# A change to a kernel

A Trainium2 kernel in raw Bass. Each change is traced through the code before it is run; then its result is given, and at the end why.

## The inputs

From the reference program:

~~~python
D_MODEL = 1024
BATCH = 1
SEQ = 512
DEPTH = 1
MEM_LEN = 256
RET_HEADS = 4
RET_HEAD_DIM = 128
RET_WIDTH = RET_HEADS * RET_HEAD_DIM
DIFF_HEADS = 4
DIFF_HALF_DIM = 64
DIFF_V_DIM = 2 * DIFF_HALF_DIM
DIFF_WIDTH = DIFF_HEADS * DIFF_V_DIM
MIX_WIDTH = RET_WIDTH + DIFF_WIDTH
IN_COLS = 4 * RET_WIDTH + 3 * DIFF_WIDTH
MEM_HEADS = 4
MEM_HEAD_DIM = D_MODEL // MEM_HEADS
D_FF = 2816
CHUNK = 128
Q_BLOCK = 128
EPS = 1e-6
NEG_BIG = -1e30
NEG_INF = -1e30
BIG = 1e30
NSA_HEADS = 16
NSA_GROUPS = 4
NSA_HPG = NSA_HEADS // NSA_GROUPS
NSA_DH = 64
NSA_SCALE = NSA_DH ** -0.5
CMP_BLOCK = 32
CMP_STRIDE = 16
CMP_HIDDEN = 128
SEL_BLOCK = 64
SEL_TOPK = 16
N_LOCAL_FORCED = 2
WINDOW = 512
SEL_QBLOCK = 32
WIN_QBLOCK = 128
ML_HEADS = 4
ML_DH = 128
ML_CHUNK = 64
CONV_WIDTH = 4
MEM_DH = 128
MEM_SCALE = MEM_DH ** -0.5
D_FF_2 = -(-8 * D_MODEL // (3 * 256)) * 256
N_BRANCH = 3
NSA_Q = NSA_HEADS * NSA_DH
NSA_KV = NSA_GROUPS * NSA_DH
ML_W = ML_HEADS * ML_DH
def setup_inputs(seed=0):
    out = dict(first_inputs(seed))
    for name, value in second_inputs(seed + 1).items():
        if name != "x":
            out[name + "_2"] = value
    return out
def setup_inputs(seed=0):
    import zlib
    import numpy as np
    out = dict(_drawn_inputs(seed))
    spreads = {}
    factors = {'norm_ffn1': 3.304,
     'ret_norm': 5.545,
     'diff_q_norm': 4.184,
     'diff_k_norm': 4.155,
     'diff_norm': 3.497,
     'norm_mem_q': 8.0,
     'norm_mem_kv': 8.0,
     'mem_q_norm': 8.0,
     'mem_k_norm': 8.0,
     'norm_ffn2': 6.054,
     'cmp_pe_k_2': 64.0,
     'ml_conv_b_2': 28.545,
     'g_mem_2': 5.377,
     'cmp_w1_k_2': 5.018,
     'cmp_w2_k_2': 5.064,
     'cmp_pe_v_2': 8.0,
     'ml_head_g_2': 8.0}
    for name, (base, spread) in spreads.items():
        noise = np.random.default_rng([zlib.crc32(name.encode()), seed]).standard_normal(out[name].shape)
        drawn = base * np.exp(spread * noise) if base else spread * noise
        out[name] = __import__('jax').numpy.asarray(drawn.astype(out[name].dtype))
    for name, factor in factors.items():
        out[name] = (out[name] * factor).astype(out[name].dtype)
    return out
~~~

## The kernel

This version passes the check below. Parts that the changes do not touch are left out, as marked.

~~~python
from contextlib import ExitStack, contextmanager
import numpy as np
import concourse.bass as bass
from concourse import mybir
F32 = mybir.dt.float32
F32R = mybir.dt.float32r
ACT = mybir.ActivationFunctionType
ALU = mybir.AluOpType
AX = mybir.AxisListType
P = 128
D = 1024
T = 512
M = 256
KD = D // P
TT = T // P
MT = M // P
FF = 2816
KF = FF // P
EPS = 1e-6
NEG = -1e30
HEADS = 4
CMP_L, CMP_S, CMP_N = 32, 16, 31
# ... lines 23 to 26 left out
RING = 4
# ... lines 28 to 31 left out
C_MQ, C_MK = 92, 94
# ... lines 33 to 37 left out
NPAR = C_PE + CMP_L
K_ID, K_ONE, K_BLK = 0, 128, 256
# ... lines 40 to 43 left out
K_CADD = 1536
# ... lines 45 to 59 left out
MIX = dict(products=36, splits=36, highs=36, free0=8, free1=8, free2=7, free3=2, free4=25, free5=25, free6=17, free7=9,
           strips=4, decays=4, scores=48, stats=17, spreads=16, sqs=16, rcp=16, rinv=16, normed=16, negmax=16, exps=32,
           dve=71, probs=16, turned=16, outs=8, gated=3, cats=4, hhis=KD, hlos=KD, plows=3, xs=8, squares=8, sums=8,
# ... lines 63 to 65 left out
KV1 = dict(products=16, pieces=2, free0=2, free1=2, free2=2, free3=2, free4=1, free5=1, free6=1, free7=1, sqs=1, rcp=1, rinv=1,
           turned=1, dve=2)
MEMA = dict(products=16, splits=16, highs=16, free0=4, free1=4, free2=4, free4=4, free5=4, free6=8, free7=4, stats=4,
            spreads=4, sqs=4, rcp=4, rinv=4, normed=4, scores=8, negmax=8, dve=20, probs=8, turned=8, outs=8, hhis=KD,
            hlos=KD, plows=3, xs=8, squares=8, sums=8, cleared=1)
NJ = 32
CMP = dict(products=4, splits=4, highs=4, free0=2, free1=2, dve=2, acts=2, stats=2, free3=2, turned=2, free6=2)
NP = NJ // 2
NSA = dict(products=4, splits=4, highs=4, free0=1, free1=1, free2=1, free3=1 + NP, heads=1, twins=1,
           scores=8 + NJ, free4=4 + NP, free5=4 + NP, cmps=4, exps=4 + NJ,
           dve=20 + NJ, probs=4 + NJ, turned=4 + NJ, free6=4 + NP, outs=2, free7=2)
GATES = dict(outs=1, free7=1, gates=1, acts=5, free2=1, dve=4, stats=2, free3=2, turned=1, free6=1)
SPREAD = dict(scores=8, free4=4, free5=4)
ML = dict(products=4, splits=4, highs=4, free0=2, free1=1, free2=1, heads=1, dve=15, convs=2, exps=4, scores=4, free4=2,
          free5=2, outs=1, turned=1, free6=1, free7=1, sqs=1, stats=1, free3=1, rcp=1, rinv=1, cats=1)
MEM2 = dict(products=3, splits=1, highs=1, free0=1, free1=1, free2=1, scores=4, free4=2, free5=2, negmax=4, exps=4,
            dve=4, probs=4, turned=4, free6=4, outs=1, free7=1)
# ... lines 83 to 89 stand in the diff
    (KF // 2, FFN_UP, [8] * 4), (1, FFN_DOWN, [k for k in CHUNKS for _ in range(KD)]),
]
def slots_used(panels):
    return panels if panels <= SLOTS else RING
def slot_loads(events):
# ... lines 95 to 97 left out
class Counts:
    def __init__(self):
        self.base = {**{f"free{b}": 1 for b in range(8)}, "cats": 1, "xs": 1}
        self.turn, self.events = None, {}
    def at(self, name, more=0):
        value = self.base.get(name, 0) + more
        if self.turn is not None and self.events.get(name, 0):
            value = self.turn * self.events[name] + value
        return value
    def past(self, events, turns=1):
        for name, k in events.items():
            self.base[name] = self.base.get(name, 0) + k * turns
        for slot, k in slot_loads(events):
            self.base[f"loads{slot}"] = self.base.get(f"loads{slot}", 0) + k * turns
# ... lines 112 to 119 left out
def build(nc, xT, memT, mem2T, par, con, tab, headtab, w8, w7, w4, gatew, cmpw1, cmpw2, outT):
    with ExitStack() as ctx:
# ... lines 122 to 127 left out
        bank = [ctx.enter_context(nc.psum_tensor(f"bank{b}", [P, 512], F32)) for b in range(8)]
        x = sb("x", KD, T)
        hhi, hlo = sbr("hhi", KD, T), sbr("hlo", KD, T)
        hid = sb("hid", KF, T)
# ... lines 132 to 138 left out
        params = sb("params", NPAR)
# ... lines 140 to 145 left out
        rinv = sb("rinv", T)
# ... lines 147 to 186 left out
        km = big8[:, 4:8, :]
        vm = memh[:, :, :].rearrange("p k m -> p (k m)").rearrange("p (t c) -> p t c", t=MT)
        gqk = lanes[:, 48:50]
# ... lines 190 to 193 left out
        ident, ones, blocks64 = consts[:, K_ID:K_ID + P], consts[:, K_ONE:K_ONE + P], consts[:, K_BLK:K_BLK + P]
        negmax, esum = lanes[:, 0:2], lanes[:, 4:8]
        negmax4, maxs4, vsum = lanes[:, 0:4], lanes[:, 20:24], lanes[:, 24:40]
        ms, root_ms = hp[:, 0:8], hp[:, 8:16]
# ... lines 198 to 217 left out
        products = sem("panel_products")
        stats = sem("sums_over_partitions")
        scores = sem("scores_made")
        turned = sem("probs_turned")
        outs = sem("attention_out")
        gates_made = sem("gates_made")
        rcp = sem("reciprocal_mean_square")
# ... lines 225 to 230 left out
        xs = sem("x_tiles")
# ... lines 232 to 237 left out
        dves = sem("vector_steps")
        rinvs = sem("inverse_rms")
        squares = sem("squares")
        sqs = sem("head_squares")
# ... lines 242 to 253 left out
        def _(sp):
            n = Counts()
            panel = {8: 0, 7: 0, 4: 0}
            source = {8: w8, 7: w7, 4: w4}
            before = RING
            for phase, (turns, events, ktiles) in enumerate(STREAM):
                c = slots_used(len(ktiles))
                per = {k: ktiles.count(k) for k in set(ktiles)}
                first = 0
# ... lines 263 to 269 stand in the diff
                            part = src[6 * h + w:6 * h + w + 2].rearrange("b p k c -> p b (k c)")
                            dst = slot[p % RING][:, 4 * h:4 * h + 4, :].rearrange("p (b k) c -> p b (k c)", b=2)
                            sp.dma_start(dst, part).then_inc(loaded[p % RING], 16)
                    before = RING
                    n.past(events)
                    continue
                if events is MEMA:
                    for p in range(16):
                        sp.wait_ge(products, n.at("products", p + 1 - RING))
                        src = w8[panel[8] + (6 * (p // 2) + 2 + p % 2 if p < 8 else 16 + p)]
                        sp.dma_start(slot[p % RING][:, :, :], src).then_inc(loaded[p % RING], 16)
                    panel[8] += 32
                    before = RING
                    n.past(events)
                    continue
                if events is MIX:
                    at = panel[8]
                    for p in range(36):
                        sp.wait_ge(products, n.at("products", p + 1 - RING))
                        dst, i, d = slot[p % RING][:, :, :], (p - 8) // 5, (p - 8) % 5
# ... lines 290 to 299 left out
                        sp.dma_start(dst, src).then_inc(loaded[p % RING], 16)
# ... lines 301 to 322 left out
            for k in range(KD):
                sp.wait_ge(xs, done + k + 1)
# ... lines 325 to 327 left out
        def _(pool):
# ... lines 329 to 335 left out
            def add_square(k, parity, width=T):
                pool.wait_ge(squares, n.at("squares", k + 1))
                pool.wait_ge(sums, n.at("sums", k))
                pool.tensor_tensor(ssum[:, 0:width], ssum[:, 0:width], sq[:, parity, 0:width],
                                   ALU.add).then_inc(sums, 1)
# ... lines 341 to 345 left out
            def split(nth, j, product=None, kt=KD, load=1):
                if product != "act":
                    pool.wait_ge(loaded[j], 16 * n.at(f"loads{j}", load))
                    pool.wait_ge(products, n.at("products", product))
                w, (high, low) = slot[j][:, 0:kt, :], (parts[nth % 2][:, c, 0:kt, :] for c in range(2))
                if product != "act":
                    pool.tensor_tensor(high, w, nought.unsqueeze(2).to_broadcast([P, KD, P]), ALU.add).then_inc(highs, 1)
                pool.wait_ge(highs, n.at("highs", nth + 1))
                pool.tensor_tensor(low, w, high.bitcast(F32), ALU.subtract).then_inc(splits, 1)
# ... lines 355 to 364 left out
            def ffn(memory=False):
# ... lines 366 to 375 left out
                for q in range(DOWN):
                    if q == 2:
                        cleared_before_turns()
                    split(q, q % RING, "act", CHUNKS[q // KD])
# ... lines 380 to 384 left out
            def out_product(events):
                cleared_before_turns()
                for q in range(KD):
                    split(q, q % RING, "act")
                    if q >= 2:
                        add_square(q - 2, q % 2)
                for k in range(KD - 2, KD):
                    add_square(k, k % 2)
                n.past(events)
            sum_tiles(0)
            n.past(SQUARES)
# ... lines 396 to 404 stand in the diff
            clear_sum(0)
            pool.wait_ge(cleared, n.at("cleared", 1))
            for p in range(30, 36):
                split(p, p % RING, "act")
                add_square(p - 30, p % 2)
            for k in range(KD - 2, KD):
# ... lines 411 to 418 stand in the diff
                                   ALU.subtract).then_inc(plows, 1)
            clear_sum(0)
            pool.wait_ge(cleared, n.at("cleared", 1))
            for p in range(10, 16):
                split(p, p % RING, "act")
# ... lines 424 to 426 left out
            n.past(MEMA)
# ... lines 428 to 433 left out
            for j in range(4):
                split(j, j, j - 1 if j >= 2 else 0)
# ... lines 436 to 458 left out
        def _(pe):
            n = Counts()
            def panel(j, out, moving, stationary_tokens=False, k0=0, ks_=KD, start=True, stop=True, load=1):
                pe.wait_ge(loaded[j], 16 * n.at(f"loads{j}", load))
# ... lines 463 to 499 left out
            def emptied(b, more=0):
                pe.wait_ge(free[b], n.at(f"free{b}", more))
# ... lines 502 to 531 left out
            def out_product(events):
                for m in range(KD):
                    if "xs" in events and m >= 2:
                        pe.wait_ge(xs, n.at("xs", m - 1))
# ... lines 536 to 547 left out
            def turn_probs(k, tile, source, p):
                pe.wait_ge(probs, n.at("probs", p))
                emptied(6, k)
                for b in range(tile):
                    mm = pe.transpose(bank[6][:, b * P:(b + 1) * P], source[:, b * P:(b + 1) * P], ident)
                mm.then_inc(turned, 1)
# ... lines 554 to 566 left out
            norm()
            n.past(NORM)
            ffn(True)
            def memory_pass(p):
                q, at = p % 4, 2 * (p // 4)
                pe.wait_ge(loaded[p % RING], 16 * n.at(f"loads{p % RING}", 2 + p // RING * 2))
                if p == 0:
                    pe.wait_ge(mems, n.at("mems"))
                for t in range(MT):
                    if q == 0:
                        emptied(at + t)
                    out = bank[at + t][:, :].rearrange("p (a c) -> p a c", a=4)
                    for j in range(2):
                        k = 2 * q + j
# ... lines 581 to 603 stand in the diff
                pe.wait_ge(splits, n.at("splits", p + 1))
                for t in range(TT):
                    tokens = slice(t * P, (t + 1) * P)
                    out = bank[banks[t]][:, :].rearrange("p (h c) -> p h c", h=HEADS)
                    if q == 0:
# ... lines 609 to 624 left out
            def dense(p, a, b):
                out, (high, low) = bank[(p - 8) % 3][:, :], (parts[p % 2][:, c, :, :] for c in range(2))
                if a == 0:
                    pe.wait_ge(splits, n.at("splits", p + 1))
                    if p >= 31:
                        pe.wait_ge(xs, n.at("xs", p - 30))
# ... lines 631 to 638 left out
            def column_sums(v, matrix=ones[:, 0:1]):
                w = matrix.shape[1]
                pe.wait_ge(sqs, n.at("sqs", v + 1))
# ... lines 642 to 647 left out
            def spread(v, w=1):
                pe.wait_ge(rinvs, n.at("rinv", v + 1))
# ... lines 650 to 677 left out
            def turn_row(i, row):
# ... lines 679 to 682 left out
                mm.then_inc(turned, 1)
# ... lines 684 to 805 left out
            last_tile(28, 7, 1)
            late(29, 0, 6, True)
            last_tile(29, 7, 1)
            last_tile(28, 3, 2).then_inc(products, 1)
            last_tile(29, 3, 2).then_inc(products, 1)
# ... lines 811 to 818 stand in the diff
                if a == 0:
                    pe.wait_ge(splits, n.at("splits", p + 1))
                    if p >= 10:
                        pe.wait_ge(xs, n.at("xs", p - 9))
                    else:
# ... lines 824 to 834 left out
            def query_sums(h):
                pe.wait_ge(sqs, n.at("sqs", h + 1))
# ... lines 837 to 851 left out
            def turn_pair(h, pair):
# ... lines 853 to 858 left out
                mm.then_inc(turned, 1)
# ... lines 860 to 976 left out
            mm.then_inc(turned, 1)
# ... lines 978 to 1003 left out
            mm.then_inc(turned, 1)
# ... lines 1005 to 1081 left out
            def normed_sum():
                pe.wait_ge(sqs, n.at("sqs"))
                stat(-1, ones, sqh[:, 0, :])
            def mlstm_turn(tails):
# ... lines 1086 to 1109 left out
                mm.then_inc(turned, 1)
# ... lines 1111 to 1151 left out
        def _(act):
            n = Counts()
            act.dma_start(params[:, :], par).then_inc(params_loaded, 16)
# ... lines 1155 to 1160 left out
            def square(k, parity, source, first=False):
                if not (first and k < 2):
                    act.wait_ge(sums, n.at("sums", k - 1))
                act.activation(sq[:, parity, 0:source.shape[1]], source, ACT.Square).then_inc(squares, 1)
            def root(k):
                act.wait_ge(rcp, n.at("rcp", k + 1))
                act.activation(rinv[:, :], var[:, :], ACT.Sqrt).then_inc(rinvs, 1)
            def head_square(k, half, source, read):
                act.wait_ge(stats, n.at("stats", read))
                act.activation(sqh[:, half, 0:source.shape[1]], source, ACT.Square).then_inc(sqs, 1)
            def copy(out, source, b, scale=1.0):
                act.activation(out, source, ACT.Copy, scale=scale).then_inc(free[b], 1)
            def high_part(nth, j, product, load=1, kt=KD):
                act.wait_ge(loaded[j], 16 * n.at(f"loads{j}", load))
                if product is not None:
                    act.wait_ge(products, n.at("products", product))
                act.activation(parts[nth % 2][:, 0, 0:kt, :], slot[j][:, 0:kt, :], ACT.Copy).then_inc(highs, 1)
            def out_product(source, written, count, events, square_of):
# ... lines 1179 to 1181 left out
                for k in range(KD):
                    act.activation(hhi[:, k, :], source[:, k, :], ACT.Copy).then_inc(hhis, 1)
# ... lines 1184 to 1189 left out
            def x_square(k):
                act.wait_ge(xs, n.at("xs", k + 1))
# ... lines 1192 to 1196 left out
            def norm(ffn=False):
# ... lines 1198 to 1201 left out
                for k in range(KD):
                    act.wait_ge(h32s, n.at("h32s", k + 1))
                    act.activation(hhi[:, k, :], h32[:, k, :], ACT.Copy).then_inc(hhis, 1)
                n.past(NORM)
            def ffn_up():
                for part in EARLY:
# ... lines 1208 to 1222 left out
                    for k in part[1]:
                        act.activation(stores[0][0][:, k, :], hid[:, k, :], ACT.Copy).then_inc(hhis, 1)
# ... lines 1225 to 1231 left out
            def ffn_down(square_of, memory=False):
                def hidden_highs(c, since=0, until=None):
                    k0 = sum(CHUNKS[:c])
                    for k in range(since, until or CHUNKS[c]):
                        act.activation(stores[c % 2][0][:, k, :], hid[:, k0 + k, :], ACT.Copy).then_inc(hhis, 1)
# ... lines 1237 to 1265 left out
            def exponential(k, width):
                act.wait_ge(negmaxs, n.at("negmax", k + 1))
                act.activation(ex[:, k % 3, 0:width], sc[:, k % 2, 0:width], ACT.Exp, bias=negmax[:, k % 2:k % 2 + 1],
                               accum_out=esum[:, k % 3:k % 3 + 1]).then_inc(exps, 1)
            def place_turned(k, i, blocks):
                act.wait_ge(turned, n.at("turned", k + 1))
                copy(PT[:, 0:blocks, i * P:(i + 1) * P],
                     bank[6][:, 0:blocks * P].rearrange("p (a b) -> p a b", a=blocks), 6)
            act.wait_ge(x_loaded, 16)
            for k in range(KD):
                square(k, k % 2, x[:, k, :], first=True)
            n.past(SQUARES)
# ... lines 1278 to 1307 stand in the diff
                act.activation(sqh[:, v % 2, :], bank[b][:, :], ACT.Square).then_inc(sqs, 1)
                copy(out, bank[b][:, :], b, gain)
            def head_root(v, w=1):
                act.wait_ge(rcp, n.at("rcp", v + 1))
                if w == 2:
                    act.activation(rinv[:, :].rearrange("p (a b) -> p a b", b=64),
                                   ms[:, 0:8].unsqueeze(2).to_broadcast([P, 8, 64]), ACT.Sqrt).then_inc(rinvs, 1)
                else:
                    act.activation(root_ms[:, 0:4], ms[:, 0:4], ACT.Sqrt).then_inc(rinvs, 1)
            def row_exponentials(i, row):
                act.wait_ge(negmaxs, n.at("negmax", 4 * i + row + 1))
                for m in range(2):
                    a, width = 2 * (row % 2) + m, (row + 1) * P
                    act.activation(exm[a][:, 0:width], scm[a][:, 0:width], ACT.Exp, bias=negmax4[:, a:a + 1],
                                   accum_out=esum[:, a:a + 1]).then_inc(exps, 1)
# ... lines 1323 to 1326 left out
            def high_tile(k):
                act.activation(hhi[:, k, :], hid[:, k, :], ACT.Copy).then_inc(hhis, 1)
# ... lines 1329 to 1396 left out
            head_squares(NORM_R[i], 7, hid[:, i, :], params[:, C_RET:C_RET + 1])
# ... lines 1398 to 1401 left out
            high_tile(3)
            for p in range(30, 36):
                high_part(p, p % RING, p - 1, load=1 + p // RING)
                x_square(p - 30)
            for k in range(KD - 2, KD):
# ... lines 1407 to 1412 stand in the diff
                    act.wait_ge(products, n.at("products", p + 1))
                    if c == 0 and h >= 1:
                        act.wait_ge(stats, n.at("stats", h))
                    made = act.activation(sqh[:, c, :], bank[c][:, :], ACT.Square)
                    if c == 1:
                        made.then_inc(sqs, 1)
                    copy((qs, ks)[h % 2][:, c, :], bank[c][:, :], c, gqk[:, c:c + 1])
                    dense_high(p + 2, 2)
                head_root(h)
            def memory_exponentials(h, pair):
                act.wait_ge(negmaxs, n.at("negmax", 2 * h + pair + 1))
                for s in range(2):
                    a = 2 * pair + s
                    made = act.activation(exm[a][:, 0:M], bank[4 + pair][:, s * M:(s + 1) * M], ACT.Exp,
                                          bias=negmax4[:, a:a + 1], accum_out=esum[:, a:a + 1])
                made.then_inc(free[4 + pair], 1)
            def place_pair(h, pair):
                act.wait_ge(turned, n.at("turned", 2 * h + pair + 1))
                copy(PT[:, 2 * (h % 2):2 * (h % 2) + 2, pair * M:(pair + 1) * M],
                     bank[6][:, :].rearrange("p (j n) -> p j n", j=MT), 6)
# ... lines 1433 to 1450 left out
            for c in range(2):
                act.wait_ge(outs, n.at("outs", 7 + c))
                act.activation(hhi[:, 6 + c, :], bank[(7, 2)[c]][:, :], ACT.Copy).then_inc(hhis, 1)
# ... lines 1454 to 1465 left out
            for k in range(KD):
                act.wait_ge(xs, n.at("xs", k + 1))
# ... lines 1468 to 1478 left out
            act.activation(lf[:, 3, :, :], lf[:, 3, :, :], ACT.Exp, scale=-1.0).then_inc(acts, 1)
# ... lines 1480 to 1487 left out
            act.activation(rows[0:4, 3, :], rows[0:4, 2, :], ACT.Exp, scale=-1.0).then_inc(acts, 1)
# ... lines 1489 to 1493 left out
            act.activation(pebias[:, 0:1], bank[3][:, bias_at:bias_at + 1], ACT.Copy).then_inc(acts, 1)
            act.wait_ge(acts, n.at("acts", 1))
            act.activation(hidk, bank[3][:, 0:all_n], ACT.Silu, bias=pebias[:, 0:1]).then_inc(free[3], 1)
            act.wait_ge(turned, n.at("turned", 1))
            act.activation(pebias[:, 1:2], bank[6][:, bias_at:bias_at + 1], ACT.Copy).then_inc(acts, 1)
# ... lines 1499 to 1508 left out
            with n.turns(act, GROUPS, NSA) as i:
# ... lines 1510 to 1518 left out
                def place_compressed(s):
                    act.wait_ge(turned, n.at("turned", s + 1))
# ... lines 1521 to 1533 left out
                for p in range(NP + 2):
                    if p >= 2:
                        for odd in range(2):
                            k, row, b = 2 * (p - 2) + odd, (p - 2) % 4, (6, 3)[odd]
                            act.wait_ge(turned, n.at("turned", 4 + k + 1))
                            copy(PTs[odd][:, 0:row + 1, row * P:(row + 1) * P],
                                 bank[b][:, 0:(row + 1) * P].rearrange("p (a b) -> p a b", a=row + 1), b)
                    if p < NP:
                        for k in (2 * p, 2 * p + 1):
                            b, width = 4 + k % 2, (p % 4 + 1) * P
                            act.wait_ge(free[b], n.at(f"free{b}", 4 + p + 1))
                            act.activation(exs[k % 4][:, 0:width], scs[k % 4][:, 0:width], ACT.Exp,
                                           bias=least[:, k % 4:k % 4 + 1], scale=-1.0,
                                           accum_out=esum[:, k % 4:k % 4 + 1]).then_inc(exps, 1)
# ... lines 1548 to 1560 left out
            with n.turns(act, HEADS, ML):
# ... lines 1562 to 1575 left out
                act.wait_ge(turned, n.at("turned", 1))
# ... lines 1577 to 1609 left out
            for k in range(KD):
                act.wait_ge(xs, n.at("xs", k + 1))
# ... lines 1612 to 1619 left out
        def _(dve):
            n = Counts()
            def reciprocal_mean(k, r, scale, eps, width=T):
                dve.wait_ge(stats, n.at("stats", k + 1))
                dve.tensor_scalar(var[:, 0:width], bank[3][:, 0:width], scale, eps, ALU.mult, ALU.add).then_inc(free[3], 1)
                dve.wait_ge(free[3], n.at("free3", k + 1))
                dve.reciprocal(var[:, 0:width], var[:, 0:width]).then_inc(rcp, 1)
                dve.wait_ge(rinvs, n.at("rinv", r + 1))
            def scaled(out, source, gain, width=T):
                return dve.scalar_tensor_tensor(out, source, gain, rinv[:, 0:width], ALU.mult, ALU.mult)
            def apply_norm(g):
                for k in range(KD + 2):
                    if k < KD:
                        scaled(h32[:, k, :], x[:, k, :], params[:, g + k:g + k + 1]).then_inc(h32s, 1)
# ... lines 1634 to 1649 left out
            def ffn_up():
                done = 0
                for turns, early in EARLY:
                    with n.turns(dve, turns, FFN_UP) as i:
                        for u in range(2):
                            dve.wait_ge(free[0], n.at("free0", u + 1))
                            dve.wait_ge(products, n.at("products", 2 * u + 2))
                            dve.tensor_tensor(tile(hid, i * 2 + (2 * done + u)), silu[:, u, :], bank[1][:, :],
                                              ALU.mult).then_inc(free[1], 1)
# ... lines 1659 to 1667 left out
            def ffn_down(memory_gain=None, into_x=True):
# ... lines 1669 to 1674 left out
                if into_x:
                    for m in range(KD):
                        dve.wait_ge(products, n.at("products", DOWN - KD + m + 1))
                        dve.scalar_tensor_tensor(x[:, m, :], bank[m][:, :], 0.5, x[:, m, :],
                                                 ALU.mult, ALU.add).then_inc(free[m], 1)
# ... lines 1680 to 1685 left out
            def out_x():
                n.past(CLEAR)
                low_parts(hid)
                for k in range(KD):
                    dve.wait_ge(products, n.at("products", k + 1))
                    dve.tensor_tensor(x[:, k, :], bank[k % 2][:, :], x[:, k, :], ALU.add).then_inc(xs, 1)
                n.past(OUT_X)
            def masked_scores(k, width, mask, b_more=0, s_more=0):
# ... lines 1694 to 1696 left out
                dve.tensor_tensor_reduce(sc[:, k % 2, 0:width], bank[b][:, 0:width], mask, 1.0, -3e38,
                                         ALU.add, ALU.max, maxs[:, k % 2:k % 2 + 1]).then_inc(free[b], 1)
                dve.wait_ge(free[b], n.at(f"free{b}", b_more + k // 2 + 1))
                dve.tensor_scalar(negmax[:, k % 2:k % 2 + 1], maxs[:, k % 2:k % 2 + 1], -1.0, None,
                                  ALU.mult).then_inc(negmaxs, 1)
            def normalise(k, width, gate=None, d_more=0, e_more=0, buffers=(ex[:, 0, :], ex[:, 1, :], ex[:, 2, :])):
# ... lines 1703 to 1705 left out
                dve.reciprocal(r, total).then_inc(dves, 1)
                dve.wait_ge(dves, n.at("dve", d_more + k + 1))
                e = buffers[k % len(buffers)][:, 0:width]
                if gate is None:
                    dve.tensor_scalar(e, e, r, None, ALU.mult).then_inc(probs, 1)
                else:
                    dve.tensor_scalar(e, e, r, gate, ALU.mult, ALU.mult).then_inc(probs, 1)
            no_mask = tables[:, K_CAUS:K_CAUS + M]
            for s in (*free, cats, xs):
                dve.sem_inc(s, 1)
            dve.wait_ge(params_loaded, 16)
            dve.wait_ge(tables_loaded, 16)
            dve.tensor_scalar(tables[:, K_CAUS:K_CAUS + T], tables[:, K_CAUS:K_CAUS + T], -1.0, None, ALU.mult)
            n.past(SQUARES)
            norm(G_FFN1)
            n.past(SQUARES)
# ... lines 1722 to 1733 stand in the diff
                done[0] += 1
                return done[0]
            def inverse_mean(v, scale, eps, w=1):
                dve.wait_ge(stats, n.at("stats", 1 + v + 1))
                s = step(dve.tensor_scalar(ms[:, 0:4 * w], bank[3][:, 0:4 * w], scale, eps, ALU.mult, ALU.add))
                dve.wait_ge(dves, n.at("dve", s))
                dve.reciprocal(ms[:, 0:4 * w], ms[:, 0:4 * w]).then_inc(rcp, 1)
            def spread_scaled(v, tile, copied, count):
                dve.wait_ge(copied, count)
                dve.wait_ge(spreads, n.at("spreads", v + 1))
                dve.tensor_tensor(tile, tile, bank[3][:, :], ALU.mult).then_inc(normed, 1)
            def decayed(i, j):
                dve.wait_ge(scores, n.at("scores", 12 * i + 8 + j + 1))
                dve.tensor_tensor(PTr[:, j, j * P:T], bank[4 + j % 2][:, 0:T - j * P], decay[:, 0:T - j * P],
                                  ALU.mult).then_inc(free[4 + j % 2], 1)
            def row_scores(i, row):
                width = (row + 1) * P
                for m in range(2):
                    a = 2 * (row % 2) + m
                    dve.wait_ge(scores, n.at("scores", 12 * i + 2 * row + m + 1))
                    dve.tensor_tensor_reduce(scm[a][:, 0:width], bank[4 + m][:, 0:width], strip[:, T - width:T], 1.0, -3e38,
                                             ALU.add, ALU.max, maxs4[:, a:a + 1]).then_inc(free[4 + m], 1)
# ... lines 1756 to 1758 left out
                dve.tensor_scalar(negmax4[:, at], maxs4[:, at], -1.0, None, ALU.mult).then_inc(negmaxs, 1)
            def row_difference(i, row):
# ... lines 1761 to 1769 left out
                if 4 * i + row >= 2:
                    dve.wait_ge(turned, n.at("turned", 4 * i + row - 1))
                dve.scalar_tensor_tensor(o_sb[:, row % 2, 0:width], e1, r1, e0, ALU.mult, ALU.add).then_inc(probs, 1)
# ... lines 1773 to 1777 left out
            def gate_head(i):
# ... lines 1779 to 1784 left out
                dve.tensor_tensor(hid[:, i, :], hid[:, i, :], silu[:, 0, :], ALU.mult).then_inc(cats, 1)
# ... lines 1786 to 1792 left out
            for t in range(TT):
                dve.wait_ge(dves, n.at("dve", 2 + t + 1))
                dve.scalar_tensor_tensor(vr[:, t, :].rearrange("p (h c) -> p h c", h=HEADS),
                                         vsum[:, 4 * t:4 * t + 4].unsqueeze(2).to_broadcast([P, HEADS, P]), -1.0 / P,
                                         bank[t][:, :].rearrange("p (h c) -> p h c", h=HEADS),
                                         ALU.mult, ALU.add).then_inc(free[t], 1)
# ... lines 1799 to 1830 left out
            inverse_mean(NORM_D[i], 1.0 / P, EPS)
# ... lines 1832 to 1840 left out
            inverse_mean(NORM_R[i], 1.0 / P, EPS)
            retention_head(i)
            gate_head(i)
            low_tile(7, 7)
            low_tile(3, 8, KD - 4)
            for m in range(KD):
                dve.wait_ge(products, n.at("products", 28 + m + 1))
                dve.tensor_tensor(x[:, m, :], bank[(20 + m) % 3][:, :], x[:, m, :], ALU.add).then_inc(xs, 1)
# ... lines 1849 to 1854 stand in the diff
                dve.wait_ge(scores, n.at("scores", 2 * h + pair + 1))
                s = step(dve.tensor_reduce(maxs4[:, at], bank[4 + pair][:, :].rearrange("p (s m) -> p s m", s=2),
                                           AX.X, ALU.max))
                dve.wait_ge(dves, n.at("dve", s))
                dve.tensor_scalar(negmax4[:, at], maxs4[:, at], -1.0, None, ALU.mult).then_inc(negmaxs, 1)
            def memory_probs(h, pair):
                at = slice(2 * pair, 2 * pair + 2)
                dve.wait_ge(free[4 + pair], n.at(f"free{4 + pair}", h + 1))
                s = step(dve.reciprocal(rsm[:, at], esum[:, at]))
                dve.wait_ge(dves, n.at("dve", s))
                for a in (2 * pair, 2 * pair + 1):
                    made = dve.tensor_scalar(exm[a][:, 0:M], exm[a][:, 0:M], rsm[:, a:a + 1], None, ALU.mult)
                made.then_inc(probs, 1)
            for h in range(HEADS):
                dve.wait_ge(stats, n.at("stats", h + 1))
                s = step(dve.tensor_scalar(ms[:, 0:4], bank[3][:, 0:4], 1.0, M * EPS, ALU.mult, ALU.add))
                dve.wait_ge(dves, n.at("dve", s))
                dve.reciprocal(ms[:, 0:4], ms[:, 0:4]).then_inc(rcp, 1)
# ... lines 1873 to 1890 left out
            for m in range(KD):
                dve.wait_ge(products, n.at("products", 8 + m + 1))
                dve.tensor_tensor(x[:, m, :], bank[m % 2][:, :], x[:, m, :], ALU.add).then_inc(xs, 1)
# ... lines 1894 to 1900 left out
            for k in range(KD):
                scaled(x[:, k, :], x[:, k, :], params[:, G_OUT + k:G_OUT + k + 1]).then_inc(xs, 1)
# ... lines 1903 to 1906 left out
            dve.tensor_tensor(ifp[:, :, :], g4[:, :, 48:56],
                              params[:, C_GATEB:C_GATEB + 8].unsqueeze(1).to_broadcast([P, TT, 8]),
                              ALU.add).then_inc(free[2], 1)
# ... lines 1910 to 1915 left out
            dve.wait_ge(turned, n.at("turned", 1))
# ... lines 1917 to 1922 left out
            dve.tensor_tensor(rows[0:4, 2, :], bank[3][0:4, :], rows[0:4, 1, :], ALU.add).then_inc(free[3], 1)
# ... lines 1924 to 1927 left out
            dve.tensor_copy(kvc[:, GROUPS, 0:CMP_L], params[:, C_PE:C_PE + CMP_L]).then_inc(dves, 1)
# ... lines 1929 to 1931 left out
            dve.wait_ge(turned, n.at("turned", 2))
# ... lines 1933 to 1938 left out
            with n.turns(dve, GROUPS, NSA):
# ... lines 1940 to 1944 left out
                def front(s):
                    c4 = sc[:, s % 2, 0:P].rearrange("p (a b) -> p a b", a=4)[:, :, 0:CMP_N]
                    add = tables[:, K_CADD + s * CMP_N:K_CADD + (s + 1) * CMP_N]
                    for odd in range(2):
                        dve.wait_ge(scores, n.at("scores", 2 * s + odd + 1))
                        dve.tensor_tensor(c4[:, odd::2, :],
                                          bank[4 + odd][:, 0:64].rearrange("p (a b) -> p a b", a=2)[:, :, 0:CMP_N],
                                          add.unsqueeze(1).to_broadcast([P, 2, CMP_N]),
                                          ALU.add).then_inc(free[4 + odd], 1)
# ... lines 1954 to 1958 left out
                def back(s):
# ... lines 1960 to 1969 left out
                    if s >= 1:
                        dve.wait_ge(turned, n.at("turned", s))
                    dve.tensor_tensor(pc[:, :, 0:CMP_N], e4, cgate.unsqueeze(2).to_broadcast([P, 4, CMP_N]),
                                      ALU.mult).then_inc(probs, 1)
# ... lines 1974 to 1979 left out
                for p in range(NP + 1):
                    if p < NP:
                        width = (p % 4 + 1) * P
                        for k in (2 * p, 2 * p + 1):
# ... lines 1984 to 1986 left out
                            dve.tensor_tensor_reduce(scs[k % 4][:, 0:width], bank[b][:, 0:width],
                                                     tables[:, K_CAUS + T - width:K_CAUS + T], 1.0, 3e38,
                                                     ALU.add, ALU.min, least[:, k % 4:k % 4 + 1]).then_inc(free[b], 1)
# ... lines 1990 to 1995 left out
            dve.wait_ge(turned, n.at("turned"))
            dve.memset(xp[:, :, 0:3], 0.0).then_inc(pads, 1)
            with n.turns(dve, HEADS, ML) as i:
                dve.tensor_scalar(hp[:, 12:16], acol[:, bass.ds(i, 1), :].rearrange("p a t -> p (a t)"), 1.0, None,
                                  ALU.mult)
                dve.tensor_scalar(hp[:, 0:C_HEADN], params[:, bass.ds(C_HEAD + i * C_HEADN, C_HEADN)], 1.0, None,
                                  ALU.mult).then_inc(heads, 1)
                dve.wait_ge(heads, n.at("heads", 1))
                for c in range(2):
                    dve.wait_ge(free[c], n.at(f"free{c}", 1))
                    y = o_sb[:, c, :]
                    for tap in range(4):
                        w = hp[:, 4 * c + tap:4 * c + tap + 1]
                        if tap == 0:
                            dve.tensor_scalar(y, xp[:, c, 0:T], w, None, ALU.mult).then_inc(dves, 1)
                        else:
                            dve.wait_ge(dves, n.at("dve", 4 * c + tap))
                            dve.scalar_tensor_tensor(y, xp[:, c, tap:tap + T], w, y, ALU.mult, ALU.add).then_inc(dves, 1)
                for j in range(TT):
                    w = T - j * P
                    dve.scalar_tensor_tensor(hid[:, 18 + j, 0:w], negM[:, bass.ds(i, 1), j * P:T].rearrange("p a t -> p (a t)"),
                                             hp[:, 12 + j:13 + j], tables[:, K_CAUST:K_CAUST + w],
                                             ALU.add, ALU.add).then_inc(dves, 1)
                for j in range(TT):
# ... lines 2020 to 2022 left out
                    dve.scalar_tensor_tensor(PT[:, j, j * P:T], bank[b][:, 0:w], P ** -0.5, hid[:, 18 + j, 0:w],
                                             ALU.mult, ALU.mult).then_inc(free[b], 1)
# ... lines 2025 to 2027 left out
                dve.reciprocal(var[:, :], var[:, :]).then_inc(dves, 1)
                dve.wait_ge(dves, n.at("dve", 14))
                dve.wait_ge(outs, n.at("outs", 1))
                dve.tensor_tensor(o_sb[:, 0, :], bank[7][:, :], var[:, :], ALU.mult).then_inc(free[7], 1)
# ... lines 2032 to 2035 left out
                dve.tensor_tensor(tile(hid, i + 8), o_sb[:, 1, :], silu[:, 0, :], ALU.mult).then_inc(cats, 1)
# ... lines 2037 to 2042 left out
            with n.turns(dve, KD, MERGE) as i:
                for j in range(3):
                    dve.wait_ge(free[0], n.at("free0", j + 1))
                    dve.wait_ge(products, n.at("products", 2 * j + 2))
                    dve.tensor_tensor(ex[:, j, :], silu[:, j, :], bank[1][:, :], ALU.mult).then_inc(free[1], 1)
# ... lines 2048 to 2104 left out
    I = {k: _np.asarray(v) for k, v in inputs.items()}
# ... lines 2106 to 2195 left out
~~~

## The check

Each version is built for the chip and then run in the instruction-level simulator with its race detector on. The run must end, and the outputs must be finite and agree with the reference within bounds. A version can fail by a data race, a semaphore race, a deadlock, NaN or inf, wrong values, a read of memory that it has not written, or a refusal by the build. The simulator fills memory that was never written with NaN and refuses most reads of bytes that still belong to an earlier tile.

## Change 1, to the kernel above

~~~diff
--- before.py
+++ after.py
@@ -83,7 +83,7 @@
 MERGE = dict(products=6, splits=3, highs=3, free0=3, free1=3, dve=2)
 STREAM = [
     (KF // 2, FFN_UP, [8] * 4), (1, FFN_DOWN, [k for k in CHUNKS for _ in range(KD)]),
-    (1, KV1, [8] * 16), (1, MIX, [8] * 36), (1, MEMA, [8] * 16),
+    (1, MIX, [8] * 36), (1, KV1, [8] * 16), (1, MEMA, [8] * 16),
     (KF // 2, FFN_UP, [8] * 4), (1, FFN_DOWN, [k for k in CHUNKS for _ in range(KD)]),
     (1, CMP, [8] * 4), (GROUPS, NSA, [8] * 4), (HEADS, ML, [8] * 4), (HEADS, MEM2, [8] * 3),
     (KD, MERGE, [8, 8, 8, 4, 8, 4]), (1, OUT_Z, [8] * 8),
@@ -263,7 +263,7 @@
                 if events is KV1:
                     for p in range(16):
                         sp.wait_ge(products, n.at("products", p + 1 - RING))
-                        first_k = panel[8] + 36 + 12 * (p // 4 % 2)
+                        first_k = panel[8] + 12 * (p // 4 % 2)
                         w = 4 * (p // 8)
                         src = w8[first_k:first_k + 12, :, 2 * (p % 4):2 * (p % 4) + 2, :]
                         for h in range(2):
@@ -396,9 +396,8 @@
             n.past(NORM)
             ffn(True)
             n.past(NORM)
-            n.past(KV1)
             for p in range(30):
-                split(p, p % RING, "act" if 10 <= p < 28 else -KV1["products"] if p < 2 else p - 1, load=1 + p // RING)
+                split(p, p % RING, "act" if 10 <= p < 28 else p - 1, load=1 + p // RING)
             for a, k in enumerate(LATE[3:]):
                 pool.wait_ge(hhis, n.at("hhis", LATE.index(k) + 1))
                 pool.tensor_tensor(hlo[:, k, :], hid[:, k, :], hhi[:, k, :].bitcast(F32), ALU.subtract).then_inc(plows, 1)
@@ -411,8 +410,9 @@
                 add_square(k, k % 2)
             n.past(MIX)
             n.past(NORM)
+            n.past(KV1)
             for p in range(10):
-                split(p, p % RING, "act" if p >= 2 else p - 1, load=1 + p // RING)
+                split(p, p % RING, "act" if p >= 2 else -KV1["products"], load=1 + p // RING)
             for a in range(3):
                 pool.wait_ge(hhis, n.at("hhis", a + 4))
                 pool.tensor_tensor(hlo[:, a + 3, :], hid[:, a + 3, :], hhi[:, a + 3, :].bitcast(F32),
@@ -581,23 +581,8 @@
                         mm = pe.matmul(out, memh[:, k, t * P:(t + 1) * P], slot[p % RING][:, j::2, :],
                                        start=(q == 0 and j == 0), stop=(q == 3 and j == 1))
                 mm.then_inc(products, 1)
-            memory_pass(0)
-            memory_pass(1)
             norm()
             n.past(NORM)
-            for p in range(2, 12):
-                memory_pass(p)
-            for b in range(4):
-                emptied(b, 1)
-            for h in range(HEADS):
-                for c in range(2):
-                    for t in range(MT):
-                        mm = pe.transpose(bank[h][:, c * M + t * P:c * M + (t + 1) * P],
-                                          km[:, 2 * (h // 2) + t, (2 * (h % 2) + c) * P:(2 * (h % 2) + c + 1) * P], ident)
-            mm.then_inc(turned, 1)
-            for p in range(12, 16):
-                memory_pass(p)
-            n.past(KV1)
             h_done = n.at("hlos")
             def values(p, banks, ready=None):
                 q, (high, low) = p % 4, (parts[p % 2][:, c, :, :] for c in range(2))
@@ -811,8 +796,23 @@
             for p in range(30, 36):
                 dense(p, 0, 24)
             n.past(MIX)
+            memory_pass(0)
+            memory_pass(1)
             norm()
             n.past(NORM)
+            for p in range(2, 12):
+                memory_pass(p)
+            for b in range(4):
+                emptied(b, 1)
+            for h in range(HEADS):
+                for c in range(2):
+                    for t in range(MT):
+                        mm = pe.transpose(bank[h][:, c * M + t * P:c * M + (t + 1) * P],
+                                          km[:, 2 * (h // 2) + t, (2 * (h % 2) + c) * P:(2 * (h % 2) + c + 1) * P], ident)
+            mm.then_inc(turned, 1)
+            for p in range(12, 16):
+                memory_pass(p)
+            n.past(KV1)
             h_done = n.at("hlos")
             def query(p, a, b):
                 out, (high, low) = bank[p % 2][:, :], (parts[p % 2][:, c, :, :] for c in range(2))
@@ -1278,30 +1278,6 @@
             norm(ffn=True)
             ffn_of_memory(1)
             norm()
-            for f in range(2):
-                act.wait_ge(products, n.at("products", 4 * (f + 1)))
-                for t in range(MT):
-                    for a in range(2):
-                        at = 4 * f + 2 * t + a
-                        sq_of = act.activation(hid[:, at // 2, (at % 2) * M:(at % 2 + 1) * M], bank[2 * f + t][:, a * M:(a + 1) * M], ACT.Square,
-                                               accum_out=ms[:, at:at + 1])
-            sq_of.then_inc(sqs, 1)
-            act.wait_ge(rcp, n.at("rcp", 1))
-            act.activation(root_ms, ms, ACT.Sqrt).then_inc(rinvs, 1)
-            act.wait_ge(rinvs, n.at("rinv", 1))
-            for f in range(2):
-                for t in range(MT):
-                    b, at = 2 * f + t, 4 * f + 2 * t
-                    act.activation(km[:, b, 0:M], bank[b][:, 0:M], ACT.Copy, scale=root_ms[:, at:at + 1])
-                    copy(km[:, b, M:2 * M], bank[b][:, M:2 * M], b, root_ms[:, at + 1:at + 2])
-            act.wait_ge(turned, n.at("turned", 1))
-            for h in range(HEADS):
-                copy(km[:, h, :], bank[h][:, :], h)
-            act.wait_ge(products, n.at("products", 16))
-            for f in range(2):
-                for t in range(MT):
-                    copy(vm[:, t, f * 512:(f + 1) * 512], bank[4 + 2 * f + t][:, :], 4 + 2 * f + t)
-            n.past(KV1)
             def head_squares(v, b, out, gain):
                 if v >= 2:
                     act.wait_ge(stats, n.at("stats", v))
@@ -1407,6 +1383,30 @@
                 x_square(k)
             n.past(MIX)
             norm()
+            for f in range(2):
+                act.wait_ge(products, n.at("products", 4 * (f + 1)))
+                for t in range(MT):
+                    for a in range(2):
+                        at = 4 * f + 2 * t + a
+                        sq_of = act.activation(hid[:, at // 2, (at % 2) * M:(at % 2 + 1) * M], bank[2 * f + t][:, a * M:(a + 1) * M], ACT.Square,
+                                               accum_out=ms[:, at:at + 1])
+            sq_of.then_inc(sqs, 1)
+            act.wait_ge(rcp, n.at("rcp", 1))
+            act.activation(root_ms, ms, ACT.Sqrt).then_inc(rinvs, 1)
+            act.wait_ge(rinvs, n.at("rinv", 1))
+            for f in range(2):
+                for t in range(MT):
+                    b, at = 2 * f + t, 4 * f + 2 * t
+                    act.activation(km[:, b, 0:M], bank[b][:, 0:M], ACT.Copy, scale=root_ms[:, at:at + 1])
+                    copy(km[:, b, M:2 * M], bank[b][:, M:2 * M], b, root_ms[:, at + 1:at + 2])
+            act.wait_ge(turned, n.at("turned", 1))
+            for h in range(HEADS):
+                copy(km[:, h, :], bank[h][:, :], h)
+            act.wait_ge(products, n.at("products", 16))
+            for f in range(2):
+                for t in range(MT):
+                    copy(vm[:, t, f * 512:(f + 1) * 512], bank[4 + 2 * f + t][:, :], 4 + 2 * f + t)
+            n.past(KV1)
             def query_tiles(h):
                 for c in range(2):
                     p = 2 * h + c
@@ -1722,12 +1722,6 @@
             ffn_up()
             ffn_down(G_MEMKV)
             norm(G_MIX)
-            dve.tensor_tensor(gqk, params[:, C_MQ:C_MQ + 2], params[:, C_MK:C_MK + 2], ALU.mult).then_inc(dves, 1)
-            dve.wait_ge(sqs, n.at("sqs", 1))
-            dve.tensor_scalar(ms, ms, 1.0 / M, EPS, ALU.mult, ALU.add).then_inc(dves, 1)
-            dve.wait_ge(dves, n.at("dve", 2))
-            dve.reciprocal(ms, ms).then_inc(rcp, 1)
-            n.past(KV1)
             done = [0]
             def step(instruction):
                 instruction.then_inc(dves, 1)
@@ -1849,6 +1843,12 @@
             assert done[0] == MIX["dve"], done
             n.past(MIX)
             norm(G_MEMQ)
+            dve.tensor_tensor(gqk, params[:, C_MQ:C_MQ + 2], params[:, C_MK:C_MK + 2], ALU.mult).then_inc(dves, 1)
+            dve.wait_ge(sqs, n.at("sqs", 1))
+            dve.tensor_scalar(ms, ms, 1.0 / M, EPS, ALU.mult, ALU.add).then_inc(dves, 1)
+            dve.wait_ge(dves, n.at("dve", 2))
+            dve.reciprocal(ms, ms).then_inc(rcp, 1)
+            n.past(KV1)
             done[0] = 0
             def memory_maxima(h, pair):
                 at = slice(2 * pair, 2 * pair + 2)
~~~

### Trace

1. Hunks in order.
   - STREAM: MIX before KV1.
   - SP: KV1 source base `panel[8] + 36` becomes `panel[8]`.
   - Pool: `past(KV1)` moves behind MIX and NORM; the product counts of the first two splits in MIX and in MEMA change.
   - PE: `memory_pass(0)`, `memory_pass(1)`, passes 2..11, the turns and passes 12..15 move behind `n.past(MIX)`. Touched: banks 0 to 7, `loaded`, `free`, `products`, `turned`, `mems`.
   - ACT: key squares into `hid` tiles 0..3 and `ms`, then copies into `km` and `vm`, move behind the post-MIX norm.
   - DVE: `gqk` and the `ms` reciprocal move likewise.

2. Does SP fetch the same weights? MEMA reads offsets 2,3, 8,9, 14,15, 20,21 and then 24..31 from its base. KV1 takes `6 * h + w` with w 0 or 4 from `first_k`, the complementary offsets in groups of six. MIX has 36 panels. Its advance stands in left-out lines, but the old 36 placed KV1 behind those panels, so dropping it fits an advance of 36. In KV1, p=0 waits for product -3, p=4 for 1, p=15 for 12; each slot's former reader is covered.

3. Can Pool overwrite `parts` too early? In MIX, split 0 waits for product -1 and split 1 for product 0. The FFN down phase has a multiple of KD=8 products, so its last reader of `parts[0]` is the second last; count -1 covers it and count 0 covers `parts[1]`. In MEMA the first two wait for -16, which after `past(KV1)` is the end of MIX. Both hold.

4. Do `memh` and `km` survive MIX? `vm` is a view of `memh`, and `km` is `big8[:, 4:8, :]`. Both formerly held keys and values across MIX until MEMA, so MIX had to leave those bytes alone. `hid` tiles 0..3 as scratch: ACT writes them after KV1 product 4, issued by PE behind MIX's last product, whose inputs were the split copies of `hid`. `gqk` is written before the MEMA queries. No fault here.

5. Is bank 0 free at the new `memory_pass(0)`? With p=0: q=0, at=0, so it waits for `loaded[0]`, for `mems`, then `emptied(0)`, that is `free[0] >= n.at("free0")`; it writes bank 0. At t=1 it writes bank 1.

6. Who read those banks last? DVE at the end of MIX: `dve.wait_ge(products, n.at("products", 28 + m + 1))`, then a read of `bank[(20 + m) % 3]` with `.then_inc(xs, 1)`. Banks for m=0..7: 2, 0, 1, 2, 0, 1, 2, 0. None of these reads raises `free`.

7. Does `free0=8` count them anyway? Values give one release per bank 0..3 (`free[t]`). Dense panels 8..27 are 20 tiles over three banks: 7, 7, 6. The sums 8, 8, 7 equal `free0=8, free1=8, free2=7` in MIX. So the output tiles are outside `free`, and the wait in step 5 is met before the output product begins.

8. Does another wait close it? PE's last MIX wait is `pe.wait_ge(xs, n.at("xs", p - 30))` at p=35, which is xs 5: tiles m=0..4 are read. m=5 (bank 1), m=6 (bank 2) and m=7 (bank 0) remain. `loaded[0]` for KV1 panel 0 rests on MIX product 33 only. `mems` belongs to the memory tiles made before MIX. `memory_pass(1)` needs only its load. The norm, whose sums rest on `xs` through ACT squares and Pool sums, now comes after both passes; formerly it stood directly behind MIX.

9. Concretely: dense(35) completes product 36 in bank 0. DVE then reads bank 0 for m=7. PE's next matmuls write bank 0 with `start=True`, then bank 1, where m=5 may be unread. Nothing orders PE behind the DVE read. The Trainium skill's PSUM page says two engines on one bank and quadrant at once collide, with wrong data for the reader, and asks for a semaphore guard by bank.

10. Remaining places: passes 4..7 use banks 2 and 3 after `past(NORM)`, so the norm's xs chain covers bank 2 and `free[3]` covers bank 3. `turned` rises once in KV1 and ACT waits for 1 past MIX's count. DVE `dve` count 2 matches two increments. The old placement followed the FFN down phase, whose DVE reads do raise `free[m]`; that is why the same wait worked there. No cycle appears, since every wait in the moved block refers to earlier work.

11. The unguarded write of banks 0 and 1 against DVE's output additions is present on every schedule and comes first. Damaged `x` values could follow, but the race detector should report the access pair. Forecast: a data race.

Verdict before the run: it fails with a data race (chance of passing: 4 in 100).

### Result

The version failed with a data race.

~~~text
PsumBankConflict: PSUM bank conflict (core 0): PE WRITE(bank1) and the earlier DVE READ(bank1) both use PSUM bank 1, partitions 0-31, and nothing orders them: the earlier instruction is DVE instruction #333 and engine PE is only synchronized with DVE instructions through #332.
Prior Instruction I-11013 : DVE TensorTensor wait:S[panel_products]>=110 out=[dt.float32@x_set+2560:[[4096, 128], [1, 512]]] in=[dt.float32@bank1_set:[[512, 128], [1, 512]], dt.float32@x_set+2560:[[4096, 128], [1, 512]]] op=AluOpType.add  update:S[x_tiles]++1
Current Instruction I-3978 :  PE Matmult wait:S[bank1_free]>=32 out=[dt.float32@bank1_set:[[512, 128], [1, 512]]] in=[dt.float32@slot0_set:[[1024, 128], [256, 4], [1, 128]], dt.float32@memh_set+128:[[2048, 128], [1, 128]]] start_tensor_calc=True stop_tensor_calc=False tile_size=(128, 128) tile_position=(0, 0) 
~~~

## Trying a fix

Steps 6 to 9 found this. `x_set+2560` is `x` tile 5, so DVE instruction #333 reads bank 1 for m=5; PE is synchronized through #332, m=4. The write is `memory_pass(0)` at t=1. PE must await all eight `xs` increments before both passes.

~~~diff
--- before.py
+++ after.py
@@ -797,4 +797,5 @@
                 dense(p, 0, 24)
             n.past(MIX)
+            pe.wait_ge(xs, n.at("xs"))
             memory_pass(0)
             memory_pass(1)
~~~

`MIX` has `xs=8`, so after `n.past(MIX)` the bare `n.at("xs")` stands for all eight additions, m=7 included. PE has issued product 36 by then, so DVE can finish and no cycle forms. The later passes and the norm stay behind the same wait. The risk left is a fault in KV1 or MEMA that the first one hid, such as a left-out panel advance or a reused buffer. Chance of passing: 86 in 100.

The patched version passed the check.

The run confirms that waiting for all eight additions removes the reported conflict, and no second fault showed; the patched version was not run on a chip. The patch cures the fault and keeps the new phase order. The overlap that it removes was itself the fault: `memory_pass(0)` starts in bank 0, which the addition for m=7 reads last, so a smaller `xs` count would not do at that place. The hunks were run only together, so none is proven alone. The left-out panel advance that the forecast named as a risk caused no failure.

## Why change 1 failed

The rule comes from the Trainium skill's PSUM page: two engines on one bank and quadrant need an ordering. Before the change, the first passes followed `ffn_down`, whose reads do `.then_inc(free[m], 1)`, while after MIX `norm()` came first.

A chip can meet this fault. The page measures TensorE writes against VectorE reads as `PSUM_COLLISION` (status 1004) with wrong data read, and a late read could also find overwritten sums.

The trace in hindsight. Steps 6 to 9 decided it and hold: the order of the banks, a `free` count that omits these reads, and a last `xs` wait that covers five tiles.

The per-bank release split in step 7 (one value release plus 7, 7 and 6 dense tiles) rests partly on left-out lines, though its sums equal the printed MIX counts. Step 2's panel advance and the norm chain in steps 8 and 10 also rest on left-out lines. The patched version supports the panel advance in the simulator, since it keeps the moved base and its outputs agree with the reference. It does not test the norm chain, because the new `xs` wait already covers all eight additions, bank 2 included. For step 7 the failure message is the evidence for bank 1: the reported write waits for `bank1_free` and is still unordered.

To carry over. When a block of matmuls moves behind another phase, list the last accesses by other engines to each PSUM bank it writes and find which semaphore those accesses raise. A bank's "free" counter does not cover reads that the preceding phase makes behind the last counted `free` increment and signals on another semaphore; some other wait, direct or through a chain, must then order the write behind them.
